# A change to a kernel

A Trainium2 kernel in Tile. Each change is traced through the code before it is run; then its result is given, and at the end why.

## The inputs

From the reference program:

~~~python
D_MODEL = 1024
BATCH = 1
SEQ = 1024
DEPTH = 2
CHUNK = 64
Q_BLOCK = 128
CONV_K = 4
EPS = 1e-6
GLA_HEADS = 4
GLA_DK = 64
GLA_DV = 128
GLA_QK = GLA_HEADS * GLA_DK
GLA_WIDTH = GLA_HEADS * GLA_DV
GLA_GATE_RANK = 16
GLA_GATE_TEMP = 16.0
DIFF_HEADS = 4
DIFF_DH = 64
DIFF_DV = 2 * DIFF_DH
DIFF_QK = DIFF_HEADS * 2 * DIFF_DH
DIFF_WIDTH = DIFF_HEADS * DIFF_DV
MIX_WIDTH = GLA_WIDTH + DIFF_WIDTH
GLA_CONV_WIDTH = 2 * GLA_QK + GLA_WIDTH
SPLIT_SIZES = (GLA_QK, GLA_QK, GLA_WIDTH, GLA_GATE_RANK, GLA_WIDTH,
               DIFF_QK, DIFF_QK, DIFF_WIDTH, DIFF_WIDTH)
IN_WIDTH = 2 * GLA_QK + 2 * GLA_WIDTH + GLA_GATE_RANK + 2 * DIFF_QK + 2 * DIFF_WIDTH
DEPTH_2 = 1
MLA_HEADS = 8
MLA_Q_LORA = 256
MLA_KV_LORA = 128
MLA_NOPE_DIM = 64
MLA_ROPE_DIM = 32
MLA_V_DIM = 64
ROPE_THETA = 10000.0
SC_DIM = 256
SC_WIDTH = 3
SSD_HEADS = 4
SSD_HEAD_DIM = 64
SSD_GROUPS = 2
SSD_STATE = 128
SSD_CONV_WIDTH = 4
SSD_CHUNK = 128
FFN_DIM = 2816
FFN_CONV_WIDTH = 3
NORM_EPS = 1e-6
def setup_inputs(seed=0):
    out = dict(first_inputs(seed))
    for name, value in second_inputs(seed + 1).items():
        if name != "x":
            out[name + "_2"] = value
    return out
def setup_inputs(seed=0):
    import zlib
    import numpy as np
    out = dict(_drawn_inputs(seed))
    spreads = {}
    factors = {'norm_g': 5.982,
     'b_gk': 8.0,
     'gla_norm_g': 8.0,
     'qn_g': 8.0,
     'kn_g': 8.0,
     'lam_q1': 5.635,
     'lam_k1': 4.347,
     'lam_q2': 4.485,
     'lam_k2': 5.793,
     'diff_norm_g': 8.0,
     'norm_mix_post_2': 28.408,
     'norm_ffn_pre_2': 20.184,
     'norm_ffn_post_2': 40.248,
     'mla_q_norm_2': 8.0,
     'mla_kv_norm_2': 8.0,
     'ssd_conv_b_2': 25.193,
     'ssd_d_2': 62.608,
     'ssd_norm_2': 37.64,
     'ffn_conv_b_2': 19.897,
     'ssd_dt_bias_2': 8.0,
     'ssd_a_log_2': 5.022}
    for name, (base, spread) in spreads.items():
        noise = np.random.default_rng([zlib.crc32(name.encode()), seed]).standard_normal(out[name].shape)
        drawn = base * np.exp(spread * noise) if base else spread * noise
        out[name] = __import__('jax').numpy.asarray(drawn.astype(out[name].dtype))
    for name, factor in factors.items():
        out[name] = (out[name] * factor).astype(out[name].dtype)
    return out
~~~

## The kernel

This version passes the check below. Parts that the changes do not touch are left out, as marked.

~~~python
import math
from contextlib import ExitStack
import numpy as np
import concourse.bass as bass
import concourse.tile as tile
from concourse import mybir
from concourse.masks import make_identity
F32 = mybir.dt.float32
F32R = mybir.dt.float32r
BF16 = mybir.dt.bfloat16
I32 = mybir.dt.int32
AF = mybir.ActivationFunctionType
ALU = mybir.AluOpType
AX = mybir.AxisListType
PSUM = bass.MemoryType.PSUM
DRAM = bass.MemoryType.DRAM
P = 128
D = 1024
S = 1024
KT = D // P
HALF = 512
NF = 22
WR = 2
EPS = 1e-6
NEG = -1.0e30
MAGIC = float(0x5F3759DF)
PI_SAFE = 3.1415925
def _vec_index():
    off, idx = 0, {}
    def put(name, n):
        nonlocal off
        idx[name] = off
        off += n
# ... lines 34 to 60 left out
VIDX, NVEC = _vec_index()
def build(ctx, tc, io, out, upto=99, dbg=None):
    nc = tc.nc
    V, A, T, G = nc.vector, nc.scalar, nc.tensor, nc.gpsimd
    const = ctx.enter_context(tc.tile_pool(name="const", bufs=1))
    wpool = ctx.enter_context(tc.tile_pool(name="wpool", bufs=2))
    small = ctx.enter_context(tc.tile_pool(name="small", bufs=4))
    dpool = ctx.enter_context(tc.tile_pool(name="dpool", bufs=1, space=DRAM))
    vec = const.tile([P, NVEC], F32, name="vec")
    nc.sync.dma_start(vec, io["vec"])
    def col(name, i=0, p0=0, p1=P):
        j = VIDX[name] + i
        return vec[p0:p1, j:j + 1]
    def col_block(name):
        return vec[:, VIDX[name]:VIDX[name] + KT]
    ident = const.tile([P, P], F32, name="ident")
    make_identity(nc, ident)
    ident_b = const.tile([P, P], BF16, name="ident_b")
    V.tensor_copy(ident_b, ident)
    ones_d = const.tile([P, P], F32, name="ones_d")
    G.memset(ones_d, 1.0 / D)
    ones_h = const.tile([P, P], F32, name="ones_h")
    G.memset(ones_h, 1.0 / 128)
    bones = const.tile([P, P], F32R, name="bones")
# ... lines 85 to 87 left out
    sel = const.tile([P, 4, P], F32, name="sel")
    for j in range(4):
        V.tensor_copy(sel[:, j, :].rearrange("p (g c) -> p g c", c=32), ident[:, 32 * j:32 * j + 32].unsqueeze(1).to_broadcast([P, 4, 32]))
    half = const.tile([P, P], BF16, name="half")
    G.memset(half, 0.0)
    G.memset(half[0:64, 64:128], NEG)
    tri = const.tile([P, P], BF16, name="tri")
    G.memset(tri, 0.0)
    G.affine_select(out=tri, in_=tri, compare_op=ALU.is_ge, fill=NEG, base=0, pattern=[[-1, P]], channel_multiplier=1)
    trit = const.tile([P, P], BF16, name="trit")
    G.memset(trit, 0.0)
    G.affine_select(out=trit, in_=trit, compare_op=ALU.is_ge, fill=NEG, base=0, pattern=[[1, P]], channel_multiplier=-1)
    def rows(shape=(P, S), dt=F32):
        return dpool.tile(list(shape), dt)
    def transpose(dst, src):
        n = src.shape[0]
        T.transpose(dst, src, ident[:n, :n])
    def load_w(src, kt, m=P, pool=None, tag="w", bufs=3, tiles=None):
        hi, lo = tiles or ((pool or wpool).tile([P, kt, m], F32R, tag=tag + e, name="w" + e, bufs=bufs) for e in "hl")
        n = kt * m
        fh, fl = (t.rearrange("p k m -> p (k m)") for t in (hi, lo))
        for a in range(0, n, HALF):
            b = min(n, a + HALF)
            raw = wpool.tile([P, HALF], F32, tag="wr", name="wr", bufs=WR)[:, :b - a]
            nc.sync.dma_start(raw, src[:, a:b])
            with tc.high_priority(offset=150):
                A.activation(fh[:, a:b], raw, AF.Copy)
                V.tensor_tensor(fl[:, a:b], raw, fh[:, a:b].bitcast(F32), ALU.subtract)
        return hi, lo
    def mm3(ps, w, r, start, stop):
        (wh, wl), (rh, rl) = w, r
        T.matmul(ps, wh, rh, start=start, stop=False)
        T.matmul(ps, wh, rl, start=False, stop=False)
        T.matmul(ps, wl, rh, start=False, stop=stop)
    def split(hi, lo, src):
        A.activation(hi, src, AF.Copy)
        V.tensor_tensor(lo, src, hi.bitcast(F32), ALU.subtract)
    def rstd_y(pss, dsts, y, eps=None):
        b = pss[0].shape[1] // 32
        n = b * len(pss)
        x, t = (small.tile([P, 64], F32, tag=f"nw{i}", name=f"nw{i}", bufs=2)[:, :n] for i in range(2))
        for i, (ps, d) in enumerate(zip(pss, dsts)):
# ... lines 130 to 136 left out
        for _ in range(3):
# ... lines 138 to 140 left out
    def spread(dst, y):
        V.transpose(out=dst, in_=y.unsqueeze(2).to_broadcast([P, y.shape[1], 32]))
    def rstd(pss, dsts, eps=None):
        b = pss[0].shape[1] // 32
        y = small.tile([P, 64], F32, tag="nw2", name="nw2", bufs=2)[:, :b * len(pss)]
        rstd_y(pss, dsts, y, eps)
        for i, d in enumerate(dsts):
            spread(d, y[:, i * b:(i + 1) * b])
    def softmax_rows(bank, dst, nk, passes, mask, sums):
        scs = []
        mx = small.tile([P, 2], F32, tag="mx", name="mx")
# ... lines 152 to 162 left out
        if len(scs) == 2:
            V.tensor_tensor(nb, nb, mx[:, 1:2], ALU.min)
        for i, (sc, n0, n1) in enumerate(scs):
            A.activation(dst[:, n0:n1], sc[:, :n1 - n0], AF.Exp, bias=nb, accum_out=sums[:, i:i + 1])
    def hsl(hf):
        return slice(hf * HALF, (hf + 1) * HALF)
    HT, hpool = [], []
    for hf in range(2):
        hpool.insert(0, ExitStack())
        hp = hpool[0].enter_context(tc.tile_pool(name=f"H{hf}", bufs=1, side="right"))
        HT.insert(0, [hp.tile([P, KT, HALF], F32R, name=f"H{e}{hf}") for e in "hl"])
    def hk(k, c0, c1):
        hf, o = divmod(c0, HALF)
        return tuple(t[:, k, o:o + c1 - c0] for t in HT[hf])
    def gemm_cols(ps, w, c0, c1, m=P):
        hi, lo = w
        for k in range(KT):
            mm3(ps, (hi[:, k, :m], lo[:, k, :m]), hk(k, c0, c1), k == 0, k == KT - 1)
# ... lines 181 to 183 left out
    def norm_split(t, xm, k, c0, c1, r, gcol, shift=None):
        V.scalar_tensor_tensor(t, xm, gcol(k), r, ALU.mult, ALU.mult)
        hi, lo = hk(k, c0, c1)
        if shift is None:
            split(hi, lo, t)
        else:
            A.activation(hi, t, AF.Identity, bias=shift(k))
            V.scalar_tensor_tensor(lo, t, shift(k), hi.bitcast(F32), ALU.add, ALU.subtract)
    mods = [[const.tile([P, KT], F32, name=f"mod{l}{p}") for p in range(3)] for l in range(2)]
    g1s = [const.tile([P, KT], F32, name=f"g1_{l}") for l in range(2)]
    PRE = (2, 4, 5)
    pre = {}
    pres = ExitStack()
    with ExitStack() as es:
        prep = pres.enter_context(tc.tile_pool(name="prep", bufs=1, space=PSUM, reuse_waits="tile"))
        pool = es.enter_context(tc.tile_pool(name="init", bufs=1))
        xt = [pool.tile([P, S], F32, name=f"x{k}") for k in range(KT)]
        crow = pool.tile([P, D], F32, name="crow")
        nc.sync.dma_start(crow, io["c"].to_broadcast([P, D]))
        for k in range(KT):
            nc.sync.dma_start(xt[k], io["xT"][k])
        t = pool.tile([P, S], F32, tag="sq0", name="sq0", bufs=2)
        A.activation(t, crow, AF.Tanh, scale=0.5)
        V.scalar_tensor_tensor(crow, t, 1.0, crow, ALU.add, ALU.mult)
        for j in PRE:
            pre[j] = [prep.tile([P, HALF], F32, name=f"pre{j}{hf}") for hf in range(2)]
        pss = pre[PRE[-1]]
        for k in range(KT):
            t = pool.tile([P, S], F32, tag="sq0", name="sq0", bufs=2)
            A.activation(t, xt[k], AF.Square)
            for hf in range(2):
                T.matmul(pss[hf], ones_d, t[:, hsl(hf)], start=k == 0, stop=k == KT - 1)
        rs = [pool.tile([P, HALF], F32, name=f"rs{hf}") for hf in range(2)]
# ... lines 217 to 219 left out
        for k in range(KT):
            acs = []
            for part in range(2):
                wt = pool.tile([P, D], F32, tag="adw", name="adw", bufs=4)
                nc.sync.dma_start(wt, io["w_ada0"][part, k])
                ac = small.tile([P, 1], F32, tag="ac", name="ac")
                V.scalar_tensor_tensor(wt, wt, 0.5, crow, ALU.mult, ALU.mult, accum_out=ac)
# ... lines 227 to 230 left out
            if k == 0:
                for j in PRE:
                    wi[j] = load_w(io["w_in"][0, j], KT, pool=pool, tag="wi", bufs=len(PRE))
            for hf in range(2):
                t = pool.tile([P, HALF], F32, tag="nt", name="nt", bufs=2)
                norm_split(t, xt[k][:, hsl(hf)], k, hf * HALF, (hf + 1) * HALF, rs[hf], lambda k: g1s[0][:, k:k + 1], lambda k: mods[0][0][:, k:k + 1])
            for j in PRE:
                for hf in range(2):
                    mm3(pre[j][hf], (wi[j][0][:, k, :], wi[j][1][:, k, :]), hk(k, hf * HALF, (hf + 1) * HALF), k == 0, k == KT - 1)
    od = dpool.tile([KT, P, S], F32, name="od")
    mixers, mixps = ExitStack(), ExitStack()
    L = mixers.enter_context(tc.tile_pool(name="L", bufs=1, reuse_waits="tile"))
    def wk(dt=F32, shape=(P, S)):
        return L.tile(list(shape), dt, tag="w", name="w", bufs=9)
    def sh(dt=F32, shape=(P, HALF)):
        return L.tile(list(shape), dt, tag="s", name="s", bufs=8)
    def big(tag, dt=F32, shape=(P, S)):
        return L.tile(list(shape), dt, tag=tag, name=tag, bufs={"w": 9, "p": 4, "ev": 2, "z": 2, "ah": 2, "al": 2}.get(tag, 1))
    def long():
        return big("al", F32, (P, HALF))
    preu = {}
    for j in PRE:
        preu[j] = wk()
        for hf in range(2):
            A.activation(preu[j][:, hsl(hf)], pre[j][hf], AF.Copy)
    pres.close()
    pm = mixps.enter_context(tc.tile_pool(name="pm", bufs=1, space=PSUM, reuse_waits="tile"))
    pc = mixps.enter_context(tc.tile_pool(name="pc", bufs=3, space=PSUM, reuse_waits="tile"))
    pt = mixps.enter_context(tc.tile_pool(name="pt", bufs=2, space=PSUM, reuse_waits="tile"))
    px = mixps.enter_context(tc.tile_pool(name="px", bufs=1, space=PSUM, reuse_waits="tile"))
    g.one_mm = False
    turns = {}
    def turn(name, n):
        turns[name] = (turns.get(name, -1) + 1) % n
        return turns[name]
    def mm_tile():
        return pm.tile([P, HALF], F32, tag="mb" if not g.one_mm and turn("mm", 2) else "ma", name="mm")
    def sc_tile():
        if g.one_mm and turn("sc", 4) == 3:
            return pm.tile([P, HALF], F32, tag="mb", name="sc")
        return pc.tile([P, HALF], F32, tag="sc", name="sc")
    def proj_steps(src, dst):
        w = load_w(src, KT)
        for hf in range(2):
            ps = mm_tile()
            gemm_cols(ps, w, hf * HALF, (hf + 1) * HALF)
            A.activation(dst[:, hsl(hf)], ps, AF.Copy)
            yield
    def proj(src, dst):
        for _ in proj_steps(src, dst):
            pass
    def tokens(dst, src, scale=1.0):
        for q in range(2):
            ps = pt.tile([P, 4, P], F32, tag="tp", name="tp")
            for i in range(4):
                transpose(ps[:, i, :], src[:, (4 * q + i) * P:(4 * q + i + 1) * P])
            A.activation(dst[:, 4 * q:4 * q + 4, :], ps, AF.Copy, scale=scale)
    def silu2(z):
        for hf in range(2):
            t, zh = sh(), z[:, hsl(hf)]
            A.activation(t, zh, AF.Tanh, scale=0.5)
            V.scalar_tensor_tensor(zh, t, 1.0, zh, ALU.add, ALU.mult)
    def token_cols(v, n):
        ps = px.tile([P, 4] + list(n), F32, tag="ax", name="tc")
        for j in range(4):
            T.matmul(ps[:, j], sel[:, j, :], v, start=True, stop=True)
        return ps
    def group_rstd(srcs, ones, c0=0, c1=S, eps=None, scale=1.0):
        pss, rs = [], []
        for src in srcs:
            for a in range(c0, c1, HALF):
                n = min(HALF, c1 - a)
                ps = pt.tile([P, HALF], F32, tag="tp", name="ms")[:, :n]
                for i, u in enumerate(src):
                    sq = sh()[:, :n]
                    A.activation(sq, u[:, a:a + n], AF.Square, scale=scale)
# ... lines 307 to 311 left out
                    G.tensor_tensor(lo, sq, hi.bitcast(F32), ALU.subtract)
                    T.matmul(ps, ones, hi, start=True, stop=False)
                    T.matmul(ps, ones, lo, start=False, stop=True)
                pss.append(ps)
        for src in srcs:
# ... lines 317 to 320 left out
    def headnorm(os_, ones, gcol, zs, dsts, c0=0, c1=S, direct=False, eps=None):
        if eps is not None:
            e = small.tile([P, 32], F32, tag="ec", name="ec", bufs=2)[:, :(c1 - c0) // 32]
# ... lines 324 to 326 left out
        for o, z, dst in zip(os_, zs, dsts):
            for a in range(c0, c1, HALF):
# ... lines 329 to 334 left out
                else:
                    nc.sync.dma_start(od[dst][:, a:b], r)
    def load_o(k, c0, c1):
        raw = sh()[:, :c1 - c0]
        nc.sync.dma_start(raw, od[k][:, c0:c1])
        split(*hk(k, c0, c1), raw)
    def sumsq(acc, src, first):
        if first:
            A.activation(acc, src, AF.Square)
        else:
            t = sh()[:, :acc.shape[1]]
            A.activation(t, src, AF.Square)
            V.tensor_tensor(acc, acc, t, ALU.add)
    def col_mean(acc):
        ps = px.tile([P, HALF], F32, tag="ax", name="nps")[:, :acc.shape[1]]
        T.matmul(ps, ones_d, acc, start=True, stop=True)
        return ps
    def slabs(tiles, n):
        return [t[:, a:a + n] for t in tiles for a in range(0, S, n)][:KT]
    cact2 = big("x4")
    nc.sync.dma_start(cact2, io["c"].to_broadcast([P, D]))
    silu2(cact2)
    later = [(0, 2, k) for k in range(KT)] + [(1, p, k) for p in range(3) for k in range(KT)]
    def ada_later(layer):
        if not later or layer == 0 and later[0][:2] == (1, 2):
            return
        l, part, k = later.pop(0)
        ac = small.tile([P, 2], F32, tag="ac2", name="ac")
        for i in range(2):
            wt = sh()
            nc.sync.dma_start(wt, io["w_ada1"][3 * l + part - 2, k, i])
            V.scalar_tensor_tensor(wt, wt, 0.5, cact2[:, hsl(i)], ALU.mult, ALU.mult, accum_out=ac[:, i:i + 1])
        b = VIDX[f"b_ada{l}"] + part * KT + k
        V.scalar_tensor_tensor(mods[l][part][:, k:k + 1], ac[:, 0:1], vec[:, b:b + 1], ac[:, 1:2], ALU.add, ALU.add)
    def layer(l, xsrc, xdst):
        lam_init = 0.8 - 0.6 * math.exp(-0.3 * l)
        win = io["w_in"][l]
        def conv_silu(j, ci):
            u = preu.pop(j, None) if l == 0 else None
            if u is None:
                u = big("p")
                proj(win[j], u)
            acc = wk()
            cw = lambda tap: col(f"conv{l}", tap * 8 + ci)
            A.activation(acc, u, AF.Copy, scale=cw(3))
            for s in (1, 2, 3):
# ... lines 381 to 386 left out
        lp = small.tile([64, 2], F32, tag="lp", name="lp", bufs=1)
        V.tensor_tensor(lp[:, 0:1], vec[0:64, lv:lv + 1], vec[0:64, lv + 1:lv + 2], ALU.mult)
        V.tensor_tensor(lp[:, 1:2], vec[0:64, lv + 2:lv + 3], vec[0:64, lv + 3:lv + 4], ALU.mult)
        lps = px.tile([P, 2], F32, tag="ax", name="ax")
        T.matmul(lps, ones_d[0:64], lp, start=True, stop=True)
        le = small.tile([P, 2], F32, tag="le", name="le", bufs=1)
        A.activation(le, lps, AF.Exp, scale=float(D))
        nlam = const.tile([P, 1], F32, name=f"nlam{l}")
        V.scalar_tensor_tensor(nlam, le[:, 1:2], -lam_init, le[:, 0:1], ALU.add, ALU.subtract)
        dg = const.tile([P, 1], F32, name=f"dg{l}")
        V.tensor_scalar(dg, col(f"diff_g{l}"), 0.5 * (1.0 - lam_init), None, ALU.mult)
        qg = const.tile([P, 1], F32, name=f"qg{l}")
        V.tensor_scalar(qg, col(f"qn{l}"), 0.125, None, ALU.mult)
        kg = col(f"kn{l}")
        gg = const.tile([P, 1], F32, name=f"gg{l}")
        V.tensor_scalar(gg, col(f"gla_g{l}"), 0.5, None, ALU.mult)
        graw = wpool.tile([P, KT, 16], F32, tag="wr", name="wr", bufs=WR)
        nc.sync.dma_start(graw, io["w_glr"][l].rearrange("p (k m) -> p k m", k=KT))
        gw = big("vl", F32R, (P, KT, 32))
        A.activation(gw[:, :, 0:16], graw, AF.Copy)
        V.tensor_tensor(gw[:, :, 16:32], graw, gw[:, :, 0:16].bitcast(F32), ALU.subtract)
        glr = big("vh", F32, (32, S))
        for hf in range(2):
            ps = mm_tile()
            for k in range(KT):
                for i, x in enumerate(hk(k, hf * HALF, (hf + 1) * HALF)):
                    T.matmul(ps[:32], gw[:, k, :], x, start=k == 0 and i == 0, stop=k == KT - 1 and i == 1)
            A.activation(glr[:, hsl(hf)], ps[:32], AF.Copy)
        wgk = long()[0:32, 0:256]
        nc.sync.dma_start(wgk, io["w_gk"][l])
        GQ, GK, GV, GZ, DQ, DK, DV, DZ = 0, 2, 4, 8, 12, 16, 20, 24
        def gla_pair(p):
            mn = wk()
            ab = wk()
            for hf in range(2):
                ps = px.tile([P, HALF], F32, tag="ax", name="ax")
# ... lines 423 to 434 left out
            a = L.tile([P, 16], F32, tag="ga", name="ga", bufs=2)
# ... lines 436 to 439 left out
            V.scalar_tensor_tensor(kc, kc, 0.5, mn, ALU.mult, ALU.mult)
            kt = wk(shape=(P, 8, P))
            tokens(kt, kc)
            vts = []
            for j in range(2):
                vc = conv_silu(GV + 2 * p + j, 4 + 2 * p + j)
                vt = wk(shape=(P, 8, P))
                tokens(vt, vc, 0.5)
                vts.append(vt)
            Ss = [wk(shape=(P, 8, P)), wk(shape=(P, 8, P))]
            prev = None
            for t in range(8):
                for c in range(2):
                    n = 2 * t + c
                    rs = slice(64 * c, 64 * c + 64)
                    ups = px.tile([P, 2, P], F32, tag="ax", name="ax")
                    for j in range(2):
                        T.matmul(ups[:, j, :], kt[rs, t, :], vts[j][rs, t, :], start=True, stop=True)
                    cur = Ss[n // 8][:, n % 8, :]
                    for j in range(2):
                        hs = slice(64 * j, 64 * j + 64)
                        if n == 0:
                            V.tensor_copy(cur[hs], ups[hs, j, :])
                        else:
                            V.scalar_tensor_tensor(cur[hs], prev[hs], a[hs, n:n + 1], ups[hs, j, :], ALU.mult, ALU.add)
                    prev = cur
            qc = conv_silu(GQ + p, p)
            os_ = [wk(), wk()]
            for qt in range(4):
                qb = big("ah", F32, (P, 4, 2, 64))
# ... lines 470 to 474 left out
                ops = px.tile([P, 4, 2, 64], F32, tag="ax", name="ax")
# ... lines 476 to 487 left out
        def diff_prep(h):
            res = Ns()
            res.eps = small.tile([P, 8], F32, tag="el", name="el", bufs=2)
# ... lines 491 to 493 left out
            proj(win[DQ + h], q)
            for i, r in enumerate(group_rstd([[k], [q]], bones)):
                u, c = ((k, kg), (q, qg))[i // 2]
                u = u[:, hsl(i % 2)]
                V.scalar_tensor_tensor(u, u, c, r, ALU.mult, ALU.mult)
            res.k, res.q = [], []
            for a, b in sl:
                t = wk(F32R)
                A.activation(t[a], k[a], AF.Copy)
                V.tensor_tensor(t[b], k[a], t[a].bitcast(F32), ALU.subtract)
                res.k.append(t)
            for hf in range(2):
                hi, lo = wk(F32R), wk(F32R)
                for m, (a, b) in enumerate(sl):
                    A.activation(hi[a, hsl(m)], q[a, hsl(hf)], AF.Copy)
                    nc.gpsimd.dma_start(hi[b, hsl(m)], hi[a, hsl(m)])
# ... lines 510 to 513 left out
            res.vl = big("vl", F32R, (P, 8, P))
            w = load_w(win[DV + h], KT)
            for hf in range(2):
                mm, v = mm_tile(), sh()
                gemm_cols(mm, w, hf * HALF, (hf + 1) * HALF)
                A.activation(v, mm, AF.Copy)
                ps = pt.tile([P, 4, P], F32, tag="tp", name="tp")
# ... lines 521 to 524 left out
        def diff_attn(r, o, sb):
            attn = []
            for i in (2 * sb, 2 * sb + 1):
                nk = (i + 1) * P
                ls = small.tile([P, 2, 2], F32, tag="ls", name="ls")
# ... lines 530 to 538 left out
                cf = small.tile([P, 1], F32, tag="cf", name="cf")
# ... lines 540 to 544 left out
            def mm(kb, c0, ah, al, start, stop):
                mm3(pv[:, c0:], (r.vh[:, kb, :], r.vl[:, kb, :]), (ah, al), start, stop)
# ... lines 547 to 549 left out
        def out_part(c0, c1, xs):
# ... lines 551 to 553 left out
            for m in range(KT):
                w = load_w(io["w_out"][l, m], KT)
                ps = mm_tile()[:, :n]
                gemm_cols(ps, w, c0, c1)
                A.activation(xs[m], ps, AF.Copy, scale=gate[:, m:m + 1])
            for m in range(KT):
                xo = big("ah", F32, (P, HALF))[:, :n]
                nc.sync.dma_start(xo, xsrc[m][:, c0:c1])
                V.tensor_tensor(xs[m], xs[m], xo, ALU.add)
                nc.sync.dma_start(xdst[m][:, c0:c1], xs[m])
                sumsq(acc, xs[m], m == 0)
            r = long()[:, :n]
            rstd([col_mean(acc)], [r])
            for k in range(KT):
                if l == 0:
                    norm_split(sh()[:, :n], xs[k], k, c0, c1, r, lambda k: g1s[1][:, k:k + 1], lambda k: mods[1][0][:, k:k + 1])
                else:
                    norm_split(sh()[:, :n], xs[k], k, c0, c1, r, lambda k: col("mix_pre", k))
        gla_pair(0)
        gla_pair(1)
        for h in range(4):
            r = diff_prep(h)
            o = wk()
            if h < 3:
                for sb in range(4):
# ... lines 579 to 589 left out
        def operand(c0, c1):
            for k in range(7):
                load_o(k, c0, c1)
            headnorm([o], ones_h, dg, [z], [7], c0, c1, True, r.eps)
# ... lines 594 to 596 left out
        operand(HALF, S)
        out_part(0, HALF, slabs([big("ev"), big("ev"), wk(), wk()], HALF))
        out_part(HALF, S, slabs([wk() for _ in range(4)], HALF))
    def pv_tile():
        if turn("pv", 2) == 0:
            g.pv = px.tile([P, HALF], F32, tag="ax", name="pv")
        i = turns["pv"]
        return g.pv[:, 256 * i:256 * i + 256]
    def weighted(attn, sb, mm):
        last = 2 * sb
        for k0 in range(0, last + 2, 2):
            ah = big("ah", F32R, (P, 4, P))
            al = big("al", F32R, (P, 4, P))
            tp = pt.tile([P, 4, P], F32, tag="tp", name="tp")
            bs = [(kb, e) for kb in range(2) for e in range(2) if k0 < last or e >= kb]
            for c, (kb, e) in enumerate(bs):
                transpose(tp[:, c, :], attn[e][:, (k0 + kb) * P:(k0 + kb + 1) * P])
            n = len(bs)
            split(ah[:, :n], al[:, :n], tp[:, :n])
            for kb in range(2):
                c0 = P if n == 3 and kb else 0
                h, lo = (t.rearrange("p c q -> p (c q)")[:, 256 * kb:256 * kb + 256 - c0] for t in (ah, al))
                mm(k0 + kb, c0, h, lo, k0 + kb == 0, k0 + kb == last + 1)
    xd = dpool.tile([KT, P, S], F32, name="xd0")
    xd1 = dpool.tile([KT, P, S], F32, name="xd1")
    xd2 = dpool.tile([KT, P, S], F32, name="xd2")
    yff = [const.tile([P, 16], F32, name=f"yff{i}") for i in range(2)]
    layer(0, io["xT"], xd)
    layer(1, xd, xd1)
    FIRST = (0, NF, 1, NF + 1)
    first = {}
    def mix():
        SSD, SC, CQ, CKV, KR = 0, 8, 14, 16, 17
        win = io["w_in2"]
        qd = dpool.tile([8, 96, S], F32, name="qd")
        kd = dpool.tile([8, 64, S], F32, name="kd")
        krd = dpool.tile([32, S], F32, name="krd")
        vd = dpool.tile([8, P, 8, 64], F32, name="vd")
# ... lines 635 to 637 left out
        c1 = float(np.float32(6.28125))
# ... lines 639 to 641 left out
        for hf in range(2):
            pi_, ang, kq = sh(I32), sh(), sh()
            nc.sync.dma_start(pi_, io["pos"][0:1, hsl(hf)].to_broadcast([P, HALF]))
            V.tensor_copy(ang, pi_)
            V.tensor_scalar(ang, ang, col("inv_freq"), None, ALU.mult)
# ... lines 647 to 655 left out
        def latent(j, n, ones, gain, scale):
            us = []
            for i in range(n):
                u = big("ev")
                proj(win[j + i], u)
                us.append(u)
            res = [(wk(F32R), wk(F32R)) for _ in us]
            for hf, r in enumerate(group_rstd([us], ones, scale=scale)):
                for i, u in enumerate(us):
                    uh = u[:, hsl(hf)]
                    V.scalar_tensor_tensor(uh, uh, gain[:, i:i + 1], r, ALU.mult, ALU.mult)
                    split(res[i][0][:, hsl(hf)], res[i][1][:, hsl(hf)], uh)
            return res
        def up(ps, w, k0, lat, hf):
            for k, (hi, lo) in enumerate(lat):
                mm3(ps, (w[0][:, k0 + k, :], w[1][:, k0 + k, :]), (hi[:, hsl(hf)], lo[:, hsl(hf)]), k == 0, k == len(lat) - 1)
        def up_tile():
            return sc_tile() if turn("up", 5) > 1 else mm_tile()
        def load_up(nm, tag):
            return load_w(io[nm], 8, tiles=[big(tag, F32R, (P, 8, P)) for _ in range(2)])
        qgain = small.tile([P, 2], F32, tag="qg", name="qg", bufs=1)
        V.tensor_scalar(qgain, vec[:, VIDX["q_norm"]:VIDX["q_norm"] + 2], 96.0 ** -0.5, None, ALU.mult)
# ... lines 678 to 682 left out
        for hf in range(2):
# ... lines 684 to 686 left out
            V.tensor_tensor(t[64:96], t[64:96], u[64:96], ALU.add)
            nc.sync.dma_start(krd[:, hsl(hf)], t[64:96])
        for t in range(8):
            ps, e = up_tile(), sh()
            a, b = (c[:, t * P:(t + 1) * P] for c in ckv[0])
            vh, vl = (w[:, 4:8, :].rearrange("p k m -> p (k m)") for w in wkv)
            T.matmul(ps, a, vh, start=True, stop=False)
            T.matmul(ps, a, vl, start=False, stop=False)
            T.matmul(ps, b, vh, start=False, stop=True)
            A.activation(e, ps, AF.Copy)
            nc.sync.dma_start(vd[:, :, t, :].rearrange("h p c -> p h c"), e.rearrange("p (h c) -> p h c", h=8))
        for w, lat, dst in ((wkv, ckv, kd), (wqn, cq, qd)):
            for p in range(4):
                for hf in range(2):
                    ps, t = up_tile(), sh()
                    up(ps, w, p * len(lat), lat, hf)
                    A.activation(t, ps, AF.Copy)
                    nc.sync.dma_start(dst[2 * p:2 * p + 2, 0:64, hsl(hf)], t)
        for quad in range(2):
            for hf in range(2):
# ... lines 707 to 711 left out
                V.tensor_tensor(t, t, u, ALU.add)
                nc.sync.dma_start(qd[4 * quad:4 * quad + 4, 64:96, hsl(hf)], t)
        dt, ab, u1 = (big("p", F32, (4, S)) for _ in range(3))
        dtb = col("dt_bias", 0, 0, 4)
# ... lines 716 to 723 left out
        ea = small.tile([4, 1], F32, tag="ea", name="ea", bufs=1)
# ... lines 725 to 735 left out
        pick = small.tile([P, 4], F32R, tag="pick", name="pick", bufs=1)
        V.tensor_tensor(pick, ident[:, 0:4], ident[:, 32:36], ALU.add)
        dps = pt.tile([P, 2, 8, 4], F32, tag="tp", name="dps")
# ... lines 739 to 741 left out
        dtc, nacs, aend, wend, dec = (L.tile([P, 8, 4], F32, name=f"dt{i}") for i in range(5))
        V.tensor_copy(dtc, dps[:, 0])
        V.tensor_scalar(nacs, dps[:, 1], -1.0, None, ALU.mult)
        def acs_rows(ps, h, hf, mask):
            T.matmul(ps, pick[:, h:h + 1].to_broadcast([P, P]), acs2[:, hsl(hf)], start=True, stop=not mask)
            if mask:
                T.matmul(ps, ident_b, trit.unsqueeze(1).to_broadcast([P, 4, P]), start=False, stop=True)
        def conv_silu(ci):
            u = big("ev")
            proj(win[SSD + 2 + ci], u)
            acc = wk()
            cw = lambda tap: col("ssd_conv", tap * 6 + ci)
            A.activation(acc, u, AF.Identity, scale=cw(3), bias=col("ssd_conv_b", ci))
            for s_ in (1, 2, 3):
# ... lines 756 to 765 left out
        for gi in range(2):
            xs = conv_silu(gi)
            Bm = conv_silu(2 + gi)
            Cm = conv_silu(4 + gi)
            xt_ = wk(shape=(P, 8, P))
            bt = wk(shape=(P, 8, P))
            tokens(xt_, xs)
            tokens(bt, Bm)
            dcs = []
            E = big("p")
            for j in range(2):
                h = 2 * gi + j
                dc = wk(shape=(P, 8, P))
                for hf in range(2):
                    ps = px.tile([P, 4, P], F32, tag="ax", name="ax")
                    acs_rows(ps, h, hf, False)
                    V.tensor_copy(aend[:, 4 * hf:4 * hf + 4, h], ps[:, :, P - 1])
                    js = slice(64 * j, 64 * j + 64)
                    A.activation(E[js, hsl(hf)], ps[js].rearrange("p c t -> p (c t)"), AF.Exp)
                    ps2 = px.tile([P, 4, P], F32, tag="ax", name="ax")
# ... lines 786 to 799 left out
            for c in range(7):
                st = px.tile([P, P], F32, tag="ax", name="ax")
# ... lines 802 to 809 left out
            for hf in range(2):
                yo = pt.tile([P, 4, P], F32, tag="tp", name="yo")
# ... lines 812 to 822 left out
                yd = pc.tile([P, 4, P], F32, tag="sc", name="yd")
                for c in range(4):
                    cc = 4 * hf + c
                    gp = px.tile([P, P], F32, tag="ax", name="ax")
# ... lines 827 to 837 left out
            ys.append(y)
        for hf, r in enumerate(group_rstd([ys], ones_d, scale=2.0)):
            for gi in range(2):
                yh = ys[gi][:, hsl(hf)]
                V.scalar_tensor_tensor(yh, yh, col("ssd_norm", gi), r, ALU.mult, ALU.mult)
                nc.sync.dma_start(od[6 + gi][:, hsl(hf)], yh)
        def short_conv(i):
            cg = big("ev")
# ... lines 846 to 850 left out
            yield from proj_steps(win[SC + i], bg)
            cw = lambda tap: col("sc_conv", tap * 2 + i)
            for hf in range(2):
                a, b = hf * HALF, (hf + 1) * HALF
# ... lines 855 to 859 left out
                V.tensor_tensor(t, t, bg[:, a:b], ALU.mult)
                nc.sync.dma_start(od[4 + i][:, a:b], t)
        def head(h):
            r = Ns()
            r.j = h % 2
            if r.j == 0:
                g.rl = small.tile([P, 2, 8, 2], F32, tag="rl", name="rl", bufs=2)
                G.memset(g.rl[:, :, 0:4, 1], 0.0)
            r.rl, r.ls = g.rl, g.rl[:, r.j]
            for nm in ("q", "k"):
                hi, lo = wk(F32R, (96, S)), wk(F32R, (96, S))
                for hf in range(2):
                    raw = sh(F32, (96, HALF))
                    if nm == "q":
                        nc.sync.dma_start(raw, qd[h][:, hsl(hf)])
                    else:
                        nc.sync.dma_start(raw[0:64], kd[h][:, hsl(hf)])
                        nc.sync.dma_start(raw[64:96], krd[:, hsl(hf)])
                    split(hi[:, hsl(hf)], lo[:, hsl(hf)], raw)
                setattr(r, nm, (hi, lo))
            r.v = big(("vh", "vl")[r.j], F32R, (P, 8, P))
            vr = sh(F32, (P, 8, 64))
            nc.sync.dma_start(vr, vd[h])
            split(r.v[:, :, 0:64], r.v[:, :, 64:128], vr)
            return r
        def mla(r, o, sb):
# ... lines 886 to 894 left out
            def mm(kb, c0, ah, al, start, stop):
                T.matmul(pv[:, c0:], r.v[:, kb, :], ah, start=start, stop=False)
                T.matmul(pv[:, c0:], r.v[:, kb, :], al, start=False, stop=stop)
            weighted(attn, sb, mm)
            t2 = sh(F32, (64, HALF))[:, :256]
            A.activation(t2, pv[64:128], AF.Copy)
            V.tensor_tensor(o[64 * r.j:64 * r.j + 64, sb * 256:(sb + 1) * 256], pv[0:64], t2, ALU.add)
        def scaled(o, rl, c0, c1):
            b0, n = c0 // P, (c1 - c0) // P
            l = small.tile([P, 2, 8], F32, tag="lc", name="lc", bufs=2)[:, :, :n]
# ... lines 905 to 907 left out
            y = small.tile([P, 32], F32, tag="yl", name="yl", bufs=2)[:, :4 * n]
            for j in range(2):
                hs = slice(64 * j, 64 * j + 64)
                V.tensor_copy(y[hs].rearrange("p (i j) -> p j i", j=4), ps[hs, :, j, :])
            for i, a in enumerate(range(c0, c1, HALF)):
                t = sh()
                spread(t, y[:, 16 * i:16 * i + 16])
                V.tensor_tensor(t, t, o[:, a:a + HALF], ALU.mult)
                yield a, t
        def out_part(c0, c1, xs, other):
            hf, n = c0 // HALF, HALF
            acc = long()
            for m in range(KT):
                w = load_w(io["w_out2"][m], KT)
                ps = mm_tile()
                gemm_cols(ps, w, c0, c1)
# ... lines 924 to 930 left out
            for m in range(KT):
                nc.sync.dma_start(xos[m], xd1[m][:, c0:c1])
            for m in range(KT):
                xo = xos[m]
                V.scalar_tensor_tensor(xs[m], xs[m], col("mix_post", m), r, ALU.mult, ALU.mult)
                V.tensor_tensor(xs[m], xs[m], xo, ALU.add)
                hi, lo = hk(m, c0, c1)
                A.activation(hi, xs[m], AF.Copy, scale=col("ffn_pre", m))
                V.scalar_tensor_tensor(lo, xs[m], col("ffn_pre", m), hi.bitcast(F32), ALU.mult, ALU.subtract)
                nc.sync.dma_start(xd2[m][:, c0:c1], xs[m])
                sumsq(acc, xs[m], m == 0)
            rstd_y([col_mean(acc)], [sh()], yff[hf])
        def operand(c0, c1, o):
            for k in (0, 1, 4, 5, 6, 7):
                load_o(k, c0, c1)
            split(*hk(3, c0, c1), next(scaled(o, r0.rl, c0, c1))[1])
        def take(steps, n=1):
            for _ in range(n):
                next(steps, None)
        g.one_mm = True
        heads = {0: head(0)}
        os_ = {}
        for pair in range(3):
            o = os_[pair] = big("z")
            for h in (2 * pair, 2 * pair + 1):
                heads[h + 1] = head(h + 1)
                if h in (2, 4):
                    for a, t in scaled(os_[pair - 1], heads[h - 2].rl, 0, S):
                        nc.sync.dma_start(od[pair - 1][:, a:a + HALF], t)
                for sb in range(4):
                    mla(heads[h], o, sb)
            if pair < 2:
                take(short_conv(pair), 99)
        r0, r1 = heads[6], head(7)
        for a, t in scaled(os_[2], heads[4].rl, 0, S):
            split(*hk(2, a, a + HALF), t)
        o = big("z")
        for r in (r0, r1):
            for sb in (0, 1):
                mla(r, o, sb)
        operand(0, HALF, o)
        g.one_mm = False
        for r in (r0, r1):
            for sb in (2, 3):
                mla(r, o, sb)
        operand(HALF, S, o)
        four = lambda: [big("ev"), big("ev"), big("p"), big("x4")]
        ws = lambda: [wk() for _ in range(4)]
        take(out_part(0, HALF, slabs(four(), HALF), ws), 99)
        for j, tags in zip(FIRST[2:], (("z", "z"), ("vh", "vl"))):
            first[j] = load_w(io["w_up"][j], KT, tiles=[big(t, F32R, (P, KT, P)) for t in tags])
        take(out_part(HALF, S, slabs(ws(), HALF), four), 99)
    mix()
    mixps.close()
    with ExitStack() as es:
        pm = es.enter_context(tc.tile_pool(name="Fpm", bufs=4, space=PSUM, reuse_waits="tile"))
        pd = es.enter_context(tc.tile_pool(name="Fpd", bufs=3, space=PSUM, reuse_waits="tile"))
        px = es.enter_context(tc.tile_pool(name="Fpx", bufs=1, space=PSUM, reuse_waits="tile"))
        u_tile = wk
        def cv_tile():
            return big("ev" if turn("cv", 3) else "x4")
        pre2 = {j: u_tile() for j in FIRST}
        ws = {j: first.get(j) or load_w(io["w_up"][j], KT) for j in FIRST}
        rff = wk()
        for hf in range(2):
            spread(rff[:, hsl(hf)], yff[hf])
        def up_half(w, u, hf):
            ps = pm.tile([P, HALF], F32, tag="mm", name="mm")
            gemm_cols(ps, w, hf * HALF, (hf + 1) * HALF)
            V.tensor_tensor(u[:, hsl(hf)], ps, rff[:, hsl(hf)], ALU.mult)
        def conv(j, u, c0, c1):
            acc = cv_tile()[:, :c1 - c0]
            cw = lambda tap: col("ffn_conv", tap * 2 * NF + j)
            A.activation(acc, u[:, c0:c1], AF.Identity, scale=cw(2), bias=col("ffn_conv_b", j))
            for s_ in (1, 2):
                o = s_ if c0 == 0 else 0
                V.scalar_tensor_tensor(acc[:, o:], u[:, c0 + o - s_:c1 - s_], cw(2 - s_), acc[:, o:], ALU.mult, ALU.add)
            return acc
        def g_tiles():
            tile_ = (lambda dt: big("z", dt)) if turn("g", 3) == 2 else wk
            return tile_(F32R), tile_(F32R)
        def gated(f, ug, uu, gh, gl, c0, c1):
            ga = conv(f, ug, c0, c1)
            ua = conv(NF + f, uu, c0, c1)
            A.activation(ga, ga, AF.Silu)
            V.tensor_tensor(ga, ga, ua, ALU.mult)
            split(gh[:, c0:c1], gl[:, c0:c1], ga)
        def load_d(f):
            return load_w(io["w_down"][f], 1, D, tiles=[big("p", F32R, (P, 1, D)) for _ in range(2)])
        ya = {}
        def yat(m, c0, c1):
            hf, o = divmod(c0, HALF)
            if (m, hf) not in ya:
                if m < 6:
                    ya[m, hf] = sh() if m < 4 else big(("ah", "al")[m - 4], F32, (P, HALF))
                else:
                    y = big(("vh", "vl")[m - 6])
                    ya[m, 0], ya[m, 1] = y[:, hsl(0)], y[:, hsl(1)]
            return ya[m, hf][:, o:o + c1 - c0]
        def down(gs, m, c0, c1, first):
            n = c1 - c0
            ps = pd.tile([P, HALF], F32, tag="dn", name="dn")[:, :n]
            for i, (gh, gl, w) in enumerate(gs):
                ms = slice(m * P, (m + 1) * P)
                mm3(ps, (w[0][:, 0, ms], w[1][:, 0, ms]), (gh[:, c0:c1], gl[:, c0:c1]), i == 0, i == 1)
            y = yat(m, c0, c1)
            if first:
                V.tensor_copy(y, ps)
            else:
                V.tensor_tensor(y, ps, y, ALU.add)
        for hf in range(2):
            for j in FIRST:
                up_half(ws[j], pre2[j], hf)
        def up_tile(j):
            u = pre2.pop(j, None)
            if u is None:
                w = load_w(io["w_up"][j], KT)
                u = u_tile()
                for hf in range(2):
                    up_half(w, u, hf)
            return u
        for f0 in range(0, NF - 2, 2):
            gs = []
            for f in (f0, f0 + 1):
                ug = up_tile(f)
                uu = up_tile(NF + f)
                gh, gl = g_tiles()
                gated(f, ug, uu, gh, gl, 0, S)
                gs.append((gh, gl))
            gs = [(gh, gl, load_d(f0 + i)) for i, (gh, gl) in enumerate(gs)]
            for m in range(KT):
                for hf in range(2):
                    down(gs, m, hf * HALF, (hf + 1) * HALF, f0 == 0)
        last = (NF - 2, NF - 1)
        us = {j: u_tile() for f in last for j in (f, NF + f)}
        gs = [g_tiles() for f in last]
        sqt = [t.bitcast(F32) for t in g_tiles()]
        xo = {}
        def ups(hf):
            for i, f in enumerate(last):
                for j in (f, NF + f):
                    up_half(load_w(io["w_up"][j], KT), us[j], hf)
                gated(f, us[f], us[NF + f], gs[i][0], gs[i][1], hf * HALF, (hf + 1) * HALF)
        def downs(c0, c1, on_pe):
            n = c1 - c0
            ps = px.tile([P, HALF], F32, tag="ax", name="nps")[:, :n]
            if not on_pe:
                acc = cv_tile()[:, :n]
            for m in range(KT):
                down(gs, m, c0, c1, False)
                y = yat(m, c0, c1)
                t = sqt[m % 2][:, hsl(m // 2 % 2)][:, :n]
                A.activation(acc if m == 0 and not on_pe else t, y, AF.Square)
                if on_pe:
                    T.matmul(ps, ones_d, t, start=m == 0, stop=m == KT - 1)
                elif m:
                    V.tensor_tensor(acc, acc, t, ALU.add)
            if not on_pe:
                T.matmul(ps, ones_d, acc, start=True, stop=True)
            return ps
        def scale_of(ps):
            r = cv_tile()[:, :ps.shape[1]]
            rstd([ps], [r])
            return r
        def finish(c0, c1, r):
            for m in range(KT):
                y = yat(m, c0, c1)
                V.scalar_tensor_tensor(y, y, col("ffn_post", m), r, ALU.mult, ALU.mult)
                V.tensor_tensor(y, y, xo[m, c0 // HALF][:, c0 % HALF:c0 % HALF + c1 - c0], ALU.add)
                nc.sync.dma_start(out[m][:, c0:c1], y)
        ups(0)
        gs = [gs[i] + (load_d(f),) for i, f in enumerate(last)]
        hpool[0].close()
        xp = es.enter_context(tc.tile_pool(name="X", bufs=1, side="right", reuse_waits="tile"))
        for h in range(2):
            xt = xp.tile([P, KT, HALF], F32, name=f"xo{h}")
            for m in range(KT):
                xo[m, h] = xt[:, m, :]
                nc.sync.dma_start(xo[m, h], xd2[m][:, hsl(h)])
        ups(1)
        ps = downs(0, HALF, False)
        r1 = scale_of(ps)
        ps = downs(HALF, HALF + 256, True)
        r2 = scale_of(ps)
        ps3 = downs(HALF + 256, S, True)
        finish(0, HALF, r1)
        finish(HALF, HALF + 256, r2)
        finish(HALF + 256, S, scale_of(ps3))
    hpool[1].close()
    mixers.close()
    if dbg is not None:
        src = {1: xd, 2: xd1, 25: xd2}.get(upto, od)
        for k in range(KT):
            nc.sync.dma_start(dbg[k], src[k])
def _cols(w, cols, kt):
    m = w[:, cols]
    return np.ascontiguousarray(m.reshape(kt, P, -1).transpose(1, 0, 2).reshape(P, -1))
def _chan(v):
    return np.asarray(v).reshape(-1, P).T
def _rep(v):
    v = np.asarray(v).reshape(-1)
    return np.tile(v, P // v.size)[:, None]
def _pad(v, p0=0):
    r = np.zeros((P, 1), np.float32)
    v = np.asarray(v).reshape(-1)
    r[p0:p0 + v.size, 0] = v
    return r
def layout(inputs):
    i = {k: np.asarray(v) for k, v in inputs.items()}
    a = {}
    vec = np.zeros((P, NVEC), np.float32)
    def put(name, arr):
        vec[:, VIDX[name]:VIDX[name] + arr.shape[1]] = arr
    put("c", _chan(i["c"]))
    for l in range(2):
        put(f"norm_g{l}", _chan(i["norm_g"][l]))
        put(f"b_ada{l}", _chan(i["b_ada"][l]))
        put(f"conv{l}", np.concatenate([_chan(i["conv_w"][l, t]) for t in range(4)], 1))
        put(f"b_gk{l}", _chan(i["b_gk"][l]))
        put(f"qn{l}", _rep(i["qn_g"][l]))
        put(f"kn{l}", _rep(i["kn_g"][l]))
        put(f"gla_g{l}", _chan(i["gla_norm_g"][l]))
        put(f"diff_g{l}", _chan(i["diff_norm_g"][l]))
        put(f"lam{l}", np.concatenate([_pad(i[n][l]) for n in ("lam_q1", "lam_k1", "lam_q2", "lam_k2")], 1))
    for nm in ("mix_pre", "mix_post", "ffn_pre", "ffn_post"):
        put(nm, _chan(i[f"norm_{nm}_2"][0]))
    a["xT"] = np.ascontiguousarray(i["x"][0].T).reshape(KT, P, S)
    ada = i["w_ada"].reshape(2, D, 3, KT, P).transpose(0, 2, 3, 4, 1).reshape(6, KT, P, D)
    a["w_ada0"] = ada[:2]
    a["w_ada1"] = ada[2:].reshape(4, KT, P, 2, HALF).transpose(0, 1, 3, 2, 4)
    a["c"] = i["c"]
# ... lines 1162 to 1185 left out
    a["w_out2"] = np.stack([_cols(i["w_out_2"][0], np.arange(c, c + P), KT) for c in range(0, D, P)])
    a["w_up"] = np.stack([_cols(i["ffn_w_up_2"][0], np.arange(c, c + P), KT) for c in range(0, 2 * NF * P, P)])
    a["w_down"] = i["ffn_w_down_2"][0].reshape(NF, P, D)
    a["pos"] = i["positions_2"]
    put("q_norm", _chan(i["mla_q_norm_2"][0]))
# ... lines 1191 to 1205 left out
def kernel(**inputs):
    import concourse.bacc as bacc
    from concourse.bass_utils import run_bass_kernel_spmd
    arrays = {f"in_{k}_dram": v for k, v in layout(inputs).items()}
    nc = bacc.Bacc("TRN2", target_bir_lowering=False, num_devices=1)
    io = {k[3:-5]: nc.dram_tensor(k, v.shape, mybir.dt.from_np(v.dtype), kind="ExternalInput").ap() for k, v in arrays.items()}
    out = nc.dram_tensor("out_0_dram", (KT, P, S), F32, kind="ExternalOutput").ap()
    with tile.TileContext(nc) as tc, ExitStack() as ctx:
        build(ctx, tc, io, out)
    r = run_bass_kernel_spmd(nc, [arrays], core_ids=[0])
    return np.ascontiguousarray(np.asarray(r.results[0]["out_0_dram"]).reshape(D, S).T).reshape(1, S, D)
~~~

## The check

Each version is built for the chip and then run in the instruction-level simulator with its race detector on. The run must end, and the outputs must be finite and agree with the reference within bounds. A version can fail by a data race, a semaphore race, a deadlock, NaN or inf, wrong values, a read of memory that it has not written, or a refusal by the build. The simulator fills memory that was never written with NaN and refuses most reads of bytes that still belong to an earlier tile. Tile gives a tile its slot at its first write; tiles of one tag take their slots in the order in which the code first writes them, while other ready work may be reordered; a deadlock over slots is found when the kernel is built. The race detector takes semaphore waits and drains, with what follows from them, as order. Queue order serves between TensorE's matmuls and transposes, except in the row-tile case below; on another engine it does not order a compute instruction's write after an earlier compute instruction's read, whatever the distance. It also counts as data races, when nothing orders them, two engines on one PSUM bank and 32-partition quadrant, reads included; two matmuls from different row tiles of one tiling mode into one bank and quadrant; and two Pool instructions in which different Q7 cores both read or both write the same 16 partitions, the cores being counted from each operand's start partition. A wait on an engine's compute instruction covers its earlier compute instructions. Most reads of SBUF or PSUM bytes last written under another tensor's name are refused, padding included.

## Change 1, to the kernel above

~~~diff
--- before.py
+++ after.py
@@ -1049,27 +1049,33 @@
                 for hf in range(2):
                     up_half(w, u, hf)
             return u
-        for f0 in range(0, NF - 2, 2):
+        def pair_down(gs, f0, hfs):
+            for hf in hfs:
+                for m in range(KT):
+                    down(gs, m, hf * HALF, (hf + 1) * HALF, f0 == 0)
+        def pair(f0, tiles):
             gs = []
             for f in (f0, f0 + 1):
                 ug = up_tile(f)
                 uu = up_tile(NF + f)
-                gh, gl = g_tiles()
+                gh, gl = tiles()
                 gated(f, ug, uu, gh, gl, 0, S)
                 gs.append((gh, gl))
-            gs = [(gh, gl, load_d(f0 + i)) for i, (gh, gl) in enumerate(gs)]
-            for m in range(KT):
-                for hf in range(2):
-                    down(gs, m, hf * HALF, (hf + 1) * HALF, f0 == 0)
+            return [(gh, gl, load_d(f0 + i)) for i, (gh, gl) in enumerate(gs)]
+        for f0 in range(0, NF - 4, 2):
+            pair_down(pair(f0, g_tiles), f0, range(2))
+        ahead = iter([[wk(F32R), wk(F32R)], [big("z", F32R), big("z", F32R)]])
+        before = pair(NF - 4, lambda: next(ahead))
         last = (NF - 2, NF - 1)
         us = {j: u_tile() for f in last for j in (f, NF + f)}
-        gs = [g_tiles() for f in last]
-        sqt = [t.bitcast(F32) for t in g_tiles()]
+        sqt = [u_tile() for _ in range(2)]
         xo = {}
         def ups(hf):
-            for i, f in enumerate(last):
+            for f in last:
                 for j in (f, NF + f):
                     up_half(load_w(io["w_up"][j], KT), us[j], hf)
+        def gates(hf):
+            for i, f in enumerate(last):
                 gated(f, us[f], us[NF + f], gs[i][0], gs[i][1], hf * HALF, (hf + 1) * HALF)
         def downs(c0, c1, on_pe):
             n = c1 - c0
@@ -1092,28 +1098,38 @@
             r = cv_tile()[:, :ps.shape[1]]
             rstd([ps], [r])
             return r
-        def finish(c0, c1, r):
-            for m in range(KT):
+        def finish(c0, c1, r, ms=range(KT)):
+            for m in ms:
                 y = yat(m, c0, c1)
                 V.scalar_tensor_tensor(y, y, col("ffn_post", m), r, ALU.mult, ALU.mult)
                 V.tensor_tensor(y, y, xo[m, c0 // HALF][:, c0 % HALF:c0 % HALF + c1 - c0], ALU.add)
                 nc.sync.dma_start(out[m][:, c0:c1], y)
+        def residual(tile_, hf, ms):
+            for m in ms:
+                t = tile_()
+                for i in range(2):
+                    xo[m + i, hf] = t[:, hsl(i)]
+                    nc.sync.dma_start(xo[m + i, hf], xd2[m + i][:, hsl(hf)])
         ups(0)
-        gs = [gs[i] + (load_d(f),) for i, f in enumerate(last)]
         hpool[0].close()
         xp = es.enter_context(tc.tile_pool(name="X", bufs=1, side="right", reuse_waits="tile"))
-        for h in range(2):
-            xt = xp.tile([P, KT, HALF], F32, name=f"xo{h}")
-            for m in range(KT):
-                xo[m, h] = xt[:, m, :]
-                nc.sync.dma_start(xo[m, h], xd2[m][:, hsl(h)])
+        gs = [[xp.tile([P, S], F32R, name=f"g{e}{i}") for e in "hl"] for i in range(2)]
+        gates(0)
+        gs = [(*gs[i], load_w(io["w_down"][f], 1, D, tiles=[xp.tile([P, 1, D], F32R, name=f"d{e}{i}") for e in "hl"])) for i, f in enumerate(last)]
+        pair_down(before, NF - 4, (0,))
+        ps = downs(0, HALF, False)
+        residual(cv_tile, 0, (0, 2))
+        r1 = scale_of(ps)
+        finish(0, HALF, r1, range(4))
+        residual(cv_tile, 0, (4, 6))
+        finish(0, HALF, r1, range(4, KT))
         ups(1)
-        ps = downs(0, HALF, False)
-        r1 = scale_of(ps)
+        gates(1)
+        residual(u_tile, 1, range(0, KT, 2))
+        pair_down(before, NF - 4, (1,))
         ps = downs(HALF, HALF + 256, True)
         r2 = scale_of(ps)
         ps3 = downs(HALF + 256, S, True)
-        finish(0, HALF, r1)
         finish(HALF, HALF + 256, r2)
         finish(HALF + 256, S, scale_of(ps3))
     hpool[1].close()
~~~

### Trace

1. The hunks, in order.
 - Hunk 1a: `pair_down(gs, f0, hfs)` replaces the inner down loop and turns (m, hf) into (hf, m). It touches the `dn` banks and the `ya` tiles (tags s, ah, al, vh, vl).
 - Hunk 1b: `pair(f0, tiles)` returns triples with `load_d` (tag p). The loop ends at `NF - 4`, and pair 18 is built with `ahead` (two w tiles, two z tiles), its downs postponed.
 - Hunk 1c: the last pair's gated tiles leave `g_tiles`. `sqt` becomes two plain w tiles. `ups` loses `gated`, which moves into `gates(hf)`.
 - Hunk 2a: `finish` takes `ms`, and `residual` loads two m blocks per [P, S] tile.
 - Hunk 2b: pool X holds four g tiles and four d tiles in place of `xo0`, `xo1`. The tail is reordered so that half 0 finishes before `ups(1)`.

2. Coverage of f. `range(0, NF - 4, 2)` gives f0 = 0, 2, ..., 16, so f = 0..17. `before = pair(NF - 4, ...)` gives f = 18, 19, and `last` is 20, 21. `pair_down(before, NF - 4, (0,))` and `(1,)` cover both halves. `first` is `f0 == 0`, true only for the first pair, so `V.tensor_copy(y, ps)` initialises each y and later pairs add. All 22 terms are added once per half, in the old order of f.

3. Does the (hf, m) order break `yat`? For f0 = 0, hf = 0: m = 0..3 take four s slots, m = 4 one ah, m = 5 one al, m = 6 takes vh and sets both `ya[6, 0]` and `ya[6, 1]`, m = 7 takes vl. For hf = 1, four more s (8 of 8), second ah, second al (2 of 2 each), and vh/vl are found in `ya`. Each half is copied before it is added to. The vh/vl slots held `first[NF + 1]`, whose last readers are the FIRST `up_half` calls, earlier in the code. No slot is short.

4. Tag w has 9 slots. `rff` stays live until the last `up_half`.
 - First pair: `pre2` 4 + rff 1 + two g pairs (turn g is 0, 1, both wk) 4 = 9 at most.
 - Pair 18: the g tiles of f = 16 (call 16, 16 % 3 = 1, wk) are freed by `pair_down(pair(16, ...))`. Then rff, ug, uu, gh, gl = 5; ug and uu of 18 go, those of 19 come, again 5.
 - Tail: rff 1 + gh, gl of 18 (2) + `us` 4 = 7, then `sqt` 2 makes exactly 9.
 - `residual(u_tile, 1, range(0, KT, 2))` first-writes 4 more. Is there room? `ups(1)` was rff's last reader and `gates(1)` the last reader of `us`, both earlier in the code. Live: 2 + 2 + 4 = 8. No later release is needed to obtain a slot, so no cycle over w exists.

5. Tag z has 2 slots. Calls 0..17 of `g_tiles` pick z at 2, 5, ..., 17; call 17 is f = 17, and its downs are in the pair f0 = 16. `ahead` makes its z tiles afterwards, and they are first written in `gated(19, ...)`. The early tile() call costs nothing, because the slot comes at first write. `next(ahead)` is called exactly twice.

6. Tag p has 4 slots. `pair` takes four through two `load_d` calls. Those of pair 18 stay until `pair_down(before, ..., (1,))`. Does anything want p in between? The last pair's down weights are passed as `xp.tile([P, 1, D], F32R, ...)`, so nothing does.

7. The riskiest count is `cv_tile`: x4 with 1 slot, ev with 2, x4 when the index is 0 mod 3. Only `gated` used it before: 20 calls times 2 = indices 0..39. `gates(0)`: 40 ev, 41 ev, 42 x4, 43 ev. Then:
 - acc in `downs(0, HALF, False)`: 44, ev.
 - residual tiles for m = 0 and 2: 45 x4, 46 ev.
 - r1 in `scale_of`: 47, ev.
 Could r1 starve, with acc and 46 both in ev? acc is last read by `T.matmul(ps, ones_d, acc, ...)`, which precedes `rstd([ps], [r])`, and r1 is computed from that ps. Its slot is therefore free when r1 is first written.
 - `residual(cv_tile, 0, (4, 6))`: 48 x4 needs tile 45, read by `finish(..., range(4))` at m = 0, 1; 49 ev needs 46, read at m = 2, 3, while r1 keeps the other ev.
 - `gates(1)`: 50 ev, 51 x4, 52 ev, 53 ev, after the second `finish`, which frees r1, 48 and 49.
 - r2 is 54 (x4) and the last r is 55 (ev).
 With any other phase of the counter this might jam; with these numbers each release lies earlier in the code than the write needing it.

8. Pool X against H. `HT.insert(0, ...)` and `hpool.insert(0, ...)` put the later-opened pool at index 0, and `hk` reads `HT[0]` for half 0. `ups(0)` is the last reader of half 0, and the close follows it; `ups(1)` reads `HT[1]`. H held 2 x 8 x 512 x 4 = 32768 bytes per partition. X now holds 4 x 4096 for g and 4 x 4096 for d = 32768, as the former two xo tiles did (2 x 16384). The names gh0..gl1 and dh0..dl1 are distinct. `reuse_waits="tile"` with Tile's tracking puts the PE reads before the ACT and DVE writes.

9. Reads of unwritten bytes. `gates(0)` writes g columns 0..511, and `downs(0, HALF)` reads only those; `gates(1)` writes 512..1023 before the later downs. `conv` at c0 = 512 reads u from column 510, written by `ups(0)`. `sqt` slices: m = 1 writes sqt[1] half 0, m = 2 sqt[0] half 1, m = 7 sqt[1] half 1; each is read just after as that same slice, and m = 0 goes to acc. In on_pe mode m = 0 writes sqt[0] first, then the matmul reads it.

10. `residual` and `finish`. For m = 6, `xo[6]` is t[:, 0:512] and `xo[7]` is t[:, 512:1024], loaded from `xd2[m + i][:, hsl(hf)]`, already written in `mix`. finish at c0 = 768 reads `xo[m, 1][:, 256:512]`. The ranges (0, 2), (4, 6) and 0, 2, 4, 6 give every m. `finish(0, ...)` changes y half 0 only after the `Square` reads and after `before` was added; later downs touch half 1.

11. Operands and scope. The `ones_d` matmul gets F32 `sqt`, as the former bitcast gave. mm3 still gets F32R pairs produced by ACT and DVE. The comprehension `(*gs[i], load_w(...))` reads the old `gs` before rebinding; `gates` uses entries 0 and 1, and `down` unpacks three. `pair` has its own local `gs`.

12. PSUM: 4 + 3 + 1 banks, unchanged. `downs` takes `ax` one at a time, each released by its rstd before the next first write. The rstd_y internals are left out, yet its shapes here are the former ones.

13. Weighing: the riskiest access is r1's first write in tag ev while the residual tile 46 holds the other slot; the matmul that reads acc closes it. Tag w peaks at exactly 9. No fault was found, so a pass is forecast.

Verdict before the run: it passes the check (chance of passing: 89 in 100).

### Result

The version passed the check.

## Why change 1 passed

A near version deadlocked:

~~~text
DeadlockException: Deadlock detected!
Tile ev_21264 (needed by I-21265, InstDMACopy from kernel.py::1112) is waiting for a slot of tag 'ev' (without tag= or offset=, a tile's tag is its name) of pool 'L' (bufs=2); all of that tag's slots are held by ev_21255, ev_21261.
Tile x4_21332 (needed by I-21341, InstActivation from kernel.py::1089) is waiting for a slot of tag 'x4' (without tag= or offset=, a tile's tag is its name) of pool 'L' (bufs=1); all of that tag's slots are held by x4_21258.
[cut]
~~~

From that version to this one:

~~~diff
--- before.py
+++ after.py
@@ -1099,12 +1099,12 @@
             rstd([ps], [r])
             return r
-        def finish(c0, c1, r):
-            for m in range(KT):
+        def finish(c0, c1, r, ms=range(KT)):
+            for m in ms:
                 y = yat(m, c0, c1)
                 V.scalar_tensor_tensor(y, y, col("ffn_post", m), r, ALU.mult, ALU.mult)
                 V.tensor_tensor(y, y, xo[m, c0 // HALF][:, c0 % HALF:c0 % HALF + c1 - c0], ALU.add)
                 nc.sync.dma_start(out[m][:, c0:c1], y)
-        def residual(tile_, hf):
-            for m in range(0, KT, 2):
+        def residual(tile_, hf, ms):
+            for m in ms:
                 t = tile_()
                 for i in range(2):
@@ -1117,12 +1117,14 @@
         gates(0)
         gs = [(*gs[i], load_w(io["w_down"][f], 1, D, tiles=[xp.tile([P, 1, D], F32R, name=f"d{e}{i}") for e in "hl"])) for i, f in enumerate(last)]
-        residual(cv_tile, 0)
         pair_down(before, NF - 4, (0,))
         ps = downs(0, HALF, False)
+        residual(cv_tile, 0, (0, 2))
         r1 = scale_of(ps)
-        finish(0, HALF, r1)
+        finish(0, HALF, r1, range(4))
+        residual(cv_tile, 0, (4, 6))
+        finish(0, HALF, r1, range(4, KT))
         ups(1)
         gates(1)
-        residual(u_tile, 1)
+        residual(u_tile, 1, range(0, KT, 2))
         pair_down(before, NF - 4, (1,))
         ps = downs(HALF, HALF + 256, True)
~~~

Tags `ev` and `x4` together have three slots. `cv_tile` gives `x4` when its counter is 0 mod 3, and twenty `gated` calls use 0..39 before `gates(0)` takes 40..43.

In the near version `residual(cv_tile, 0)` came before the downs and asked for four tiles, 44..47: ev, x4, ev, ev. Their only readers are in `finish`, which needs `r1`, which needs `acc` from `downs(0, HALF, False)`. The message fits tile by tile: ev_21255 and ev_21261 hold both `ev` slots, x4_21258 holds `x4`, and the fourth load's ev_21264 waits. x4_21332, wanted by an InstActivation, is likely `acc`, number 48, written by `Square`. So the readers that would free the slots wait on a tile that needs one of those slots.

In the passing version `acc` is 44 (ev) and comes first. `residual(cv_tile, 0, (0, 2))` then holds only 45 (x4) and 46 (ev). `r1`, 47 (ev), reuses the slot `acc` leaves after `T.matmul(ps, ones_d, acc, start=True, stop=True)`. `finish(0, HALF, r1, range(4))` reads 45 and 46 before `residual(cv_tile, 0, (4, 6))` asks for 48 (x4) and 49 (ev), so every release lies ahead of the write that needs it. The deciding rule, a slot at first write with same-tag tiles in code order, is Tile's, applied when the kernel is built, as the check's description says; the slot counts are in the code.

On a chip. No chip run of this version is shown, and a pass in the simulator leaves that open.

The trace in hindsight. The forecast was right. Step 7 decided it: it fixed the counter from the twenty `gated` calls, placed `acc`, `r1` and the four residual tiles by slot, and showed that 48 waits on 45 and 49 on 46, both read by the first `finish`. The recounts agree: 9 slots of `w` at the peak, 32768 bytes each for H and X, and 4 + 3 + 1 banks. Step 12 leans on the left-out inside of `rstd_y`, as it says. The pass settles the doubts over slots of `w`, `z`, `p`, `ev` and `x4` at build. Step 7's remark that any other phase of the counter might jam is not borne out by the same count: with `acc` at 0 or 1 mod 3, each release still lies earlier in the code than the write needing it. Those phases were not run.

To carry over. When prefetched tiles move into a tag shared with scratch, count the slots they hold until their last reader, and check that no scratch tile which any of their readers depends on needs one of the same slots. With a rotating tag choice, work out the counter's real value at that point.
